# A change to a kernel

A Trainium2 kernel in raw Bass. Each change is traced through the code before it is run; then its result is given, and at the end why.

## The inputs

From the reference program:

~~~python
D_MODEL = 1024
BATCH = 1
SEQ = 1024
DEPTH = 1
DEC_BATCH = 8
DEC_SEQ = 1
PAST_LEN = 8192
PAGE_SIZE = 128
MIX_WIDTH = D_MODEL
SSM_WIDTH = MIX_WIDTH // 2
CONV_WIDTH = MIX_WIDTH - SSM_WIDTH
SSM_GROUP = 16
N_SSM_GROUPS = SSM_WIDTH // SSM_GROUP
SSM_STATE = 64
CONV_K = 3
CONV_HEADS = 8
D_FF = 2816
IN_PROJ_WIDTH = SSM_WIDTH + 3 * CONV_WIDTH
EPS = 1e-6
DT_MIN = 1e-3
DT_MAX = 1e-1
kernel_name = "hymba_s5_shortconv_macaron_step"
~~~

The reference program's inputs, by name, type and shape:

~~~text
x_prompt: float32 [1, 1024, 1024]
x_sample: float32 [8, 1, 1024]
state_ssm_re: float32 [1, 8, 32, 64]
state_ssm_im: float32 [1, 8, 32, 64]
state_conv: float32 [1, 8, 2, 512]
ffn1_norm: float32 [1, 1024]
ffn1_w_gate: float32 [1, 1024, 2816]
ffn1_w_up: float32 [1, 1024, 2816]
ffn1_w_down: float32 [1, 2816, 1024]
mix_norm: float32 [1, 1024]
w_in: float32 [1, 1024, 2048]
ssm_lambda_re: float32 [1, 32, 64]
ssm_lambda_im: float32 [1, 32, 64]
ssm_log_dt: float32 [1, 32]
ssm_b_re: float32 [1, 32, 64, 16]
ssm_b_im: float32 [1, 32, 64, 16]
ssm_c_re: float32 [1, 32, 16, 64]
ssm_c_im: float32 [1, 32, 16, 64]
ssm_d: float32 [1, 512]
ssm_w_glu: float32 [1, 512, 512]
ssm_b_glu: float32 [1, 512]
conv_w: float32 [1, 3, 512]
w_out: float32 [1, 1024, 1024]
ffn2_norm: float32 [1, 1024]
ffn2_w_gate: float32 [1, 1024, 2816]
ffn2_w_up: float32 [1, 1024, 2816]
ffn2_w_down: float32 [1, 2816, 1024]
final_norm: float32 [1024]
~~~

## The kernel

This version passes the check below. Parts that the changes do not touch are left out, as marked.

~~~python
from contextlib import ExitStack
import numpy as np
import concourse.bass as bass
from concourse import mybir
F32 = mybir.dt.float32
F32R = mybir.dt.float32r
ALU = mybir.AluOpType
ACT = mybir.ActivationFunctionType
P = 128
D = 1024
DC = D // P
SEQ = 1024
DEC = 8
S8 = 8
NK = SEQ // S8
NT = SEQ + DEC
TB = 3
TW = NT // TB
QW = TW // 4
NPAIR = TB * DC // 2
XN = TB * DC
FF = 2816
NF = FF // P
W = 512
WC = W // P
# ... lines 26 to 28 left out
NS = 64
# ... lines 30 to 32 left out
YC = DEC + NK
# ... lines 34 to 40 left out
        self.slot, self.before = slot, before
# ... lines 42 to 47 left out
    def weigh(name, slot, times=1):
        weights[name] = (slot, loaded[slot])
        loaded[slot] += times
    def add(name, slot, weighted=False, times=1, weights_in=None):
# ... lines 52 to 59 left out
    for j, slot in enumerate((2, 1, 0, 1)):
# ... lines 61 to 83 left out
UNITS, WEIGHTS = plan()
# ... lines 85 to 91 left out
DOWN1, DOWNC, DOWNS = 0, NF, NF + WC
TILES = TB * DC
# ... lines 94 to 100 left out
PASSES = 2 * PAIRS2
A11, A12, A21, A22, S1, S2, S3, S4 = range(8)
B13, B23, B11, B21, B22, T1, T2, T3, T4 = range(9)
PRODUCTS = {"V1a": (A11, B13, "v", True, False), "V1b": (A12, B23, "v", False, True),
            "M1": (A11, B11, "x", True, True), "M2": (A12, B21, "y", True, True),
            "M6": (S2, T2, "x", True, True), "M5": (S1, T1, "v", True, True),
            "M7": (S3, T3, "x", True, True), "V2a": (A21, B13, "y", True, False),
            "M3": (S4, B22, "v", True, True), "M4": (A22, T4, "x", True, True),
# ... lines 109 to 132 stand in the diff
    q, r = divmod(n, 6)
    return TB - 1 - r // 2, 2 * q + r % 2
TILE_AFTER = [1 + 43 * n // TILES for n in range(TILES)]
def hybrid_trunk(nc, a, o):
    ctx = ExitStack()
    def sb(name, shape, dt=F32, stack=ctx):
        return stack.enter_context(nc.sbuf_tensor(name, shape, dt))
    def sem(name):
        return ctx.enter_context(nc.semaphore(name))
    def dram(name, shape):
        return nc.dram_tensor(name, shape, F32, kind="Internal").ap()
    with ctx:
# ... lines 145 to 153 left out
        RAW = sb("RAW", [P, 3, D])
# ... lines 155 to 158 left out
        S = sb("S", [P, NT])
        T = sb("T", [P, NT])
# ... lines 161 to 175 left out
        XD = sb("XD", [DEC, D], F32, st)
# ... lines 177 to 180 left out
        T2RAW = sb("T2RAW", [P, 4, TW], F32, st)
        sb("over_HH", [P, 2 * NT - 4 * TW], F32, st)
        st2 = ExitStack()
        B12 = sb("B12", [P, 4, TW], F32, st2)
# ... lines 185 to 212 left out
        AST = [sb(f"AST{n}", [P, 512], F32, st) for n in range(2)]
# ... lines 214 to 238 left out
        X = sb("X", [P, S8, D], F32, st)
# ... lines 240 to 263 left out
        UH, UL, UR = [None] * 8, [None] * 8, [None] * 8
# ... lines 265 to 289 left out
        def xh(u):
            return XHM[:, u] if u < 6 else XHX[:, u - 6]
        def xl(u):
            return XLM[:, u] if u < 6 else XLX[:, u - 6]
        def xr(u):
            return XRM[:, u] if u < 6 else XRX[:, u - 6]
# ... lines 296 to 299 left out
        AB = [[PAIRS[0][:, 0:512], PAIRS[0][:, 512:1024], PAIRS[2][:, 0:512]],
              [PAIRS[1][:, 0:512], PAIRS[1][:, 512:1024], PAIRS[2][:, 512:1024]]]
        DB = [ctx.enter_context(nc.psum_tensor(f"bank_down{b}", [P, 512], F32)) for b in range(2)]
# ... lines 303 to 315 left out
        gate_done = sem("gate_done")
# ... lines 317 to 327 left out
        xn_tmp = sem("xn_tmp")
# ... lines 329 to 368 left out
        small_out = sem("small_out")
        st_out = sem("st_out")
        gf_in = sem("gf_in")
        out_done = sem("out_done")
        y_out = [sem(f"y_out_{n}") for n in range(4)]
        a_in = [sem(f"a_in_{k}") for k in range(4)]
        s_made = sem("s_made")
        u_hi = sem("u_hi")
        unit_ready = [sem(f"unit_ready_{k}") for k in range(8)]
        xu_hi = sem("xu_hi")
        t_made = sem("t_made")
        xu_ready = [sem(f"xu_ready_{u}") for u in range(9)]
        products = sem("products")
        copied = sem("copied")
        summed = sem("summed")
        silu_done = sem("silu_done")
        h_raw = sem("h_raw")
# ... lines 386 to 393 left out
        block = ctx.enter_context(nc.Block())
# ... lines 395 to 400 left out
        BANK = [{"x": AB[g][0], "y": AB[g][1], "v": AB[g][2]} for g in range(2)]
        def gated(block):
            return (S, T)[block[0]][:, cols(block[1])]
# ... lines 404 to 441 left out
        def take(eng, unit, bank=0):
# ... lines 443 to 462 left out
        def _(sp):
            def load(slot, n, src):
                if not (isinstance(n, int) and n == 0):
                    sp.wait_ge(w_split[slot], n)
                dst = RAW[:, slot, :]
                if len(src.shape) == 3:
                    dst = dst.rearrange("p (c m) -> p c m", m=P)[:, 0:src.shape[1]]
# ... lines 470 to 535 left out
            for j in range(WC):
                q = slice(4 * j, 4 * j + 4)
                sp.dma_start(T0[:, q], T0D[:, q]).then_inc(y_tab[j], 16)
                for g2 in range(2):
                    half = slice(g2 * NS, (g2 + 1) * NS)
# ... lines 541 to 568 left out
            for j in range(2, WC):
                load_named(("glu", j))
                load(2, DOWNS + j - 1, down_rows(a["w_out"][0], j - 1))
            load(*WEIGHTS["last_s"], down_rows(a["w_out"][0], 3))
            wide = [a[name][0].rearrange("(c p) m -> p c m", p=P) for name in ("ffn2_w_gate", "ffn2_w_up")]
            def load_unit(t, k):
# ... lines 575 to 612 stand in the diff
                        sp.wait_ge(xn_tmp, 3 * XN)
                    load_quarter(4 * p)
                if t + 2 < PASSES:
                    load_unit(t + 2, A21)
                if g == 0:
                    load_quarter(4 * p + 1)
                    load_quarter(4 * p + 2)
# ... lines 620 to 626 stand in the diff
                sp.wait_ge(out_done, n + 1)
                if s < S8:
                    sp.dma_start(y_rows[:, s, :], OUT[:, n % 4, :]).then_inc(y_out[n % 4], 16)
# ... lines 630 to 634 left out
        def _(pe):
            def product3(out, wh, wl, xh, xl, first, last):
                pe.matmul(out, wh, xh, start=first, stop=False)
                pe.matmul(out, wh, xl, start=False, stop=False)
                return pe.matmul(out, wl, xh, start=False, stop=last)
# ... lines 640 to 643 left out
            def down_tile(d, par, tb, j):
                slot = down_weights(d)[0]
                out, free = down_bank(d, DC * tb + j)
                if isinstance(d, int) and d == 0 and tb == 0 and j < 2:
                    pe.wait_ge(par_free, 3)
                elif isinstance(free, Unit):
                    pe.wait_ge(banks_free[free.slot], free.full(2))
                else:
                    pe.wait_ge(down_free, free)
# ... lines 653 to 663 left out
            def project(unit, weight, xh=XH, xl=XL, k=DC, x_wait=None, down=None):
                slot, number = weight
# ... lines 666 to 683 left out
            def project_two(units, weights, k, after):
                for tb in range(TB):
                    for unit in units:
                        bank_wait(unit, tb)
                    for group in (((0, 1),) if k > 0 and tb < TB - 1 else ((0,), (1,))):
                        if tb == 0:
                            for n in group:
                                slot, number = weights[n]
# ... lines 692 to 704 left out
            def norm_sums(free, k, pairs):
                for m in pairs:
                    tb, n = divmod(m, DC // 2)
                    if n == 0:
                        pe.wait_ge(banks_free[free.slot], free.full(tb))
                    pe.wait_ge(acc_done, NPAIR * (k - 1) + m + 1)
                    for q in range(4):
                        last = pe.matmul(AB[1][tb][0:QW, TW + q:TW + q + 1], pair_of(k, m)[:, q * QW:(q + 1) * QW],
                                         ONES[:, 0:1], start=n == 0 and q == 0, stop=n == DC // 2 - 1 and q == 3)
                    last.then_inc(sums_done, 1)
            def norm_spread(k, tb):
                n = TB * (k - 1) + tb
                pe.wait_ge(rcp_done, n + 1)
                for q in range(4):
                    last = pe.matmul(AB[1][tb][:, q * QW:(q + 1) * QW], RQ[:, n, q:q + 1].broadcast_to([QW, P]),
                                     IDENT[0:QW, 0:QW], start=True, stop=True)
                last.then_inc(spread_full, 1)
            def last_down(d, free, k):
                down_start(d)
                for tb in range(TB):
                    pe.wait_ge(h_ready, 3 * d + tb + 1)
                    for j in range(DC):
                        down_tile(d, d % 2, tb, j)
                        if tb == 1 and j == 0:
                            norm_sums(free, k, (0, 1))
                        if tb == 1 and j == 4:
                            norm_sums(free, k, (2, 3))
                        if tb == 2 and j == 0:
                            norm_spread(k, 0)
# ... lines 734 to 743 stand in the diff
                project_two((ug, uu), (WEIGHTS["gate" + which], FIRST_UP[which]), k, after)
                if between is not None:
                    between()
# ... lines 747 to 756 left out
            def keep_clock(bank, times):
                for n in range(times):
                    pe.transpose(bank[:, (n % 4) * P:(n % 4 + 1) * P], IDENT[:, :], IDENT[:, :])
# ... lines 760 to 771 left out
            def x_spread(s):
                m = P if s < S8 else DEC
                bank, earlier = x_bank(s)
# ... lines 775 to 802 left out
            after = last_down(DOWN1 + NF - 1, UNITS["up1"].at(NF - 1), 1)
# ... lines 804 to 835 left out
            for c in range(WC):
# ... lines 837 to 839 left out
                if c == 0:
                    keep_clock(DB[0], 60)
                    pe.wait_ge(u_in, 16 * 10)
                    for n, items in enumerate(V_BANKS):
                        unit, b = UNITS[("v", n // 3)], n % 3
                        bank_wait(unit, b)
                        for q, i in enumerate(items):
                            ri, g = divmod(i, GP)
                            for g2 in range(2):
                                half = slice(g2 * NS, (g2 + 1) * NS)
# ... lines 850 to 890 left out
            for j in range(WC):
                if j >= 2:
                    pe.wait_ge(down_free, TILES * (DOWNS + j - 2) + 20)
                project(UNITS[("glu", j)], WEIGHTS[("glu", j)], ZH, ZL, WC, x_wait=zw if j == 0 else None)
                if j >= 1:
# ... lines 896 to 905 stand in the diff
                pe.wait_ge(dq_ready, 4 * p + q + 1)
                pe.wait_ge(h_split, len(BLOCKS) * p + 6 - tb)
                at = TILES * p + n
                if at >= 2:
                    pe.wait_ge(pair_free, at - 1)
                hi, lo, _ = quarter(4 * p + q)
                out = DB[at % 2][:, 0:TW]
                for x in range(2):
# ... lines 914 to 970 stand in the diff
                m = NK if s < S8 else DEC
                for c in range(DC):
# ... lines 973 to 975 left out
            for n in range(TILES):
# ... lines 977 to 984 left out
        def _(act):
            def split_hi(slot, n, k=DC, unit=None, down=None):
# ... lines 987 to 991 left out
                act.activation(WH[:, slot, 0:k * P], RAW[:, slot, 0:k * P], ACT.Copy).then_inc(w_hi[slot], 1)
            def h_hi(d, par, tb, wait):
                act.wait_ge(*wait)
                if not (isinstance(d, int) and d < 2):
                    act.wait_ge(down_full, TILES * (d - 1))
                act.activation(HH[:, par, cols(tb)], T[:, cols(tb)], ACT.Copy).then_inc(hi_done, 1)
            def upper(k, i):
                tb, c = divmod(i, DC)
                act.wait_ge(xn_tmp, XN * k + i + 1)
                act.activation(XH[:, c, cols(tb)], ring(i), ACT.Copy).then_inc(xn_hi, 1)
            def spread(n, columns, src):
                act.wait_ge(spread_full, n + 1)
                act.activation(R[:, columns], src, ACT.Copy).then_inc(spread_free, 1)
            def x_upper(i, u):
# ... lines 1006 to 1014 stand in the diff
                    if t == 0:
                        act.wait_ge(gate_done, TB * WC)
# ... lines 1017 to 1025 stand in the diff
                        i = DC * tb + c
                        act.wait_ge(down_free, TILES * d + DC * tb + c + 1)
                        if i >= 6:
# ... lines 1029 to 1043 left out
                if k == 2:
                    act.wait_ge(unit_ready[A21], 1)
                    act.wait_ge(unit_ready[A22], 1)
# ... lines 1047 to 1069 left out
            def ffn(which, down):
                ug, uu = UNITS["gate" + which], UNITS["up" + which]
                wg, wu = GATE[which], UP[which]
                def silu(f, blocks=range(TB)):
                    for tb in blocks:
                        act.wait_ge(banks_full[0], ug.at(f).full(tb))
                        if not (isinstance(f, int) and f == 0):
                            act.wait_ge(banks_free[1], uu.at(f - 1).full(tb))
                        else:
                            take(act, ug, tb)
                            wait_xn(act, 0 if down == 0 else 2)
                        act.activation(S[:, cols(tb)], AB[0][tb][:, 0:TW], ACT.Silu).then_inc(banks_free[0], 1)
# ... lines 1082 to 1117 left out
            def x_rms(s):
                src, m = (X[:, s, :], P) if s < S8 else (XD[:, :], DEC)
# ... lines 1120 to 1162 left out
            def next_split(name):
                i = WEIGHTED.index(name)
                slot, number = WEIGHTS[name]
# ... lines 1166 to 1168 left out
            for j in range(WC):
                unit = UNITS[("u", j)]
                dst = (S, T)[j % 2]
# ... lines 1172 to 1183 left out
            for n in range(12):
# ... lines 1185 to 1190 left out
                else:
                    if n == 8:
                        act.wait_ge(disc_p, 5)
                    src = AB[unit.slot][b][0:32, :].rearrange("p (g n) -> p g n", n=P)
# ... lines 1195 to 1206 left out
            for c in range(WC):
# ... lines 1208 to 1220 left out
                if c == 0:
                    act.wait_ge(xs_zero, 1)
                    for n, items in enumerate(V_BANKS):
# ... lines 1224 to 1226 left out
                        src = AB[vu.slot][b][:, 0:len(items) * YC].rearrange("p (q n) -> p q n", n=YC)
# ... lines 1228 to 1255 left out
            act.activation(VO[:, :], AB[unit.slot][0][0:16, :], ACT.Copy).then_inc(banks_free[unit.slot], 3)
# ... lines 1257 to 1259 left out
            for tb in range(TB):
                for j in range(WC):
# ... lines 1262 to 1264 left out
                    act.activation(ZH[:, j, cols(tb)], ZT[:, j, cols(tb)], ACT.Copy).then_inc(z_hi, 1)
            split_hi(2, DOWNS, down=DOWNS - 1)
            for j in range(WC):
                unit = UNITS[("glu", j)]
                for tb in range(TB):
                    act.wait_ge(banks_full[unit.slot], unit.full(tb))
                    if j > 0:
                        act.wait_ge(gate_done, 3 * (j - 1) + tb + 1)
# ... lines 1273 to 1275 left out
                for tb in range(TB):
                    h_hi(DOWNS + j, j % 2, tb, (gate_done, 3 * j + tb + 1))
                if j < 2:
                    next_split(("glu", j + 2))
                if j == 3:
# ... lines 1281 to 1290 stand in the diff
                act.wait_ge(dq_in[quarter_slot(n)], 16 if n == 4 * PAIRS2 - 1 else 16 * (n // 3 + 1))
                act.activation(quarter(n)[0][:, :], quarter(n)[2][:, :], ACT.Copy).then_inc(dq_hi, 1)
            def silu(t, name, bank, block):
                act.wait_ge(products, products_after(t, name))
                act.activation(gated(block), BANK[0][bank][:, 0:TW], ACT.Silu).then_inc(silu_done, 1)
            def silu_sum(t, name, block):
                act.wait_ge(summed, sum_count(t, name))
                act.activation(gated(block), gated(block), ACT.Silu).then_inc(silu_done, 1)
            def copy_m1(t):
                act.wait_ge(products, products_after(t, "M1"))
                act.activation((gated, hidden)[t % 2]((0, 1)), BANK[t % 2]["x"][:, 0:TW], ACT.Copy).then_inc(copied, 1)
            def h_hi2(p, n):
# ... lines 1303 to 1334 stand in the diff
                    silu_sum(t, "C22", (1, 2))
                    unit_hi(t + 1, S3)
                    unit_hi(t + 1, A21)
                    quarter_hi(4 * p)
# ... lines 1339 to 1346 stand in the diff
                    if p >= 1:
                        act.wait_ge(pair_full, TILES * p)
                    h_hi2(p, 0)
                    copy_m1(t)
# ... lines 1351 to 1382 left out
        def _(dve):
            def f(t):
                return t.bitcast(F32)
# ... lines 1386 to 1414 left out
            def scaled(k, i):
                tb, c = divmod(i, DC)
                if k < 2 and i >= 6:
                    dve.wait_ge(*low_count(k, i - 6))
                dve.scalar_tensor_tensor(ring(i) if k < 2 else x_raw(i), HT[:, c, cols(tb)], GAIN[:, k, c:c + 1], R[:, cols(tb)], ALU.mult,
                                         ALU.mult).then_inc(xn_tmp, 1)
# ... lines 1421 to 1433 left out
            def norm(k, d, scale, splits=()):
# ... lines 1435 to 1461 left out
                def x_lower(i, u):
                    dve.wait_ge(xu_hi, i + 1)
                    dve.tensor_tensor(xl(u)[:, i % 4], x_raw(i), f(xh(u)[:, i % 4]), ALU.subtract).then_inc(xu_ready[u], 1)
                for i in range(3, DC):
# ... lines 1466 to 1472 stand in the diff
                    scaled(k, i)
# ... lines 1474 to 1502 stand in the diff
                def mul(n, tb):
                    if isinstance(n, int) and n == 0:
                        take(dve, uu, tb)
# ... lines 1506 to 1545 left out
            def parameters():
# ... lines 1547 to 1552 left out
                for ri in range(2):
                    dve.wait_ge(par_full, 2 + ri)
                    for g2 in range(2):
                        half = slice(g2 * NS, (g2 + 1) * NS)
                        src = DB[1 - ri][half, :].rearrange("p (g e c) -> p g e c", e=2, c=C16)[:, :, g2, :]
# ... lines 1558 to 1608 left out
            steps = [0]
# ... lines 1610 to 1702 left out
            def unit_lo(t, k):
                if k == A11:
                    dve.wait_ge(s_made, made_count(t, S3))
                if k == A12 or k == S2:
                    dve.wait_ge(s_made, made_count(t, S4))
                if k == S1:
                    dve.wait_ge(s_made, made_count(t, S2))
                dve.wait_ge(u_hi, hi_count(t, k))
                dve.tensor_tensor(UL[k][:, :], UR[k][:, :], f(UH[k][:, :]), ALU.subtract).then_inc(unit_ready[k], 1)
            def quarter_lo(n):
                dve.wait_ge(dq_hi, n + 1)
                hi, lo, raw = quarter(n)
                dve.tensor_tensor(lo[:, :], raw[:, :], f(hi[:, :]), ALU.subtract).then_inc(dq_ready, 1)
            def pair_add(p, n):
                tb, j = tile_of(p, n)
                at = TILES * p + n
                dve.wait_ge(pair_full, at + 1)
                dve.scalar_tensor_tensor(HT[:, j, cols(tb)], DB[at % 2][:, 0:TW], 0.5, HT[:, j, cols(tb)], ALU.mult, ALU.add
                                         ).then_inc(pair_free, 1)
# ... lines 1722 to 1728 stand in the diff
                dve.tensor_tensor(at(dst), BANK[t % 2][bank][:, 0:TW], at(block), ALU.add).then_inc(summed, 1)
            def u2_c11(t):
                combine(t, "U2", "M6", "x", (0, 1), (0, 2))
                combine(t, "C11", "M2", "y", (0, 1), (0, 1))
            def u3_c22_u4(t):
                combine(t, "U3", "M7", "x", (0, 2), (1, 1), "U2")
# ... lines 1735 to 1740 left out
            def mul(t, name, bank, block):
                p = t // 2
                dve.wait_ge(products, products_after(t, name))
                dve.wait_ge(silu_done, silu_count(p, block))
                dve.tensor_tensor(hidden(block), BANK[1][bank][:, 0:TW], gated(block), ALU.mult).then_inc(h_raw, 1)
            def mul_sum(t, name, block):
                p = t // 2
                dve.wait_ge(summed, sum_count(t, name))
                dve.wait_ge(silu_done, silu_count(p, block))
                dve.tensor_tensor(hidden(block), hidden(block), gated(block), ALU.mult).then_inc(h_raw, 1)
            def h_lo2(p, n):
                x, tb = BLOCKS[n]
# ... lines 1753 to 1772 stand in the diff
                        if name == "V2a":
                            unit_lo(t + 1, S1)
                            unit_lo(t + 1, A11)
                        if name == "M3":
                            c12(t)
                            unit_lo(t + 1, S3)
# ... lines 1779 to 1783 left out
                        if name == "V2b":
                            quarter_lo(4 * p + 1)
                    else:
                        if name == "V1b":
                            mul(t, "V1b", "v", (0, 0))
                        if name == "M2":
                            h_lo2(p, 0)
# ... lines 1791 to 1803 stand in the diff
                            h_lo2(p, 2)
                        if name == "M3":
                            c12(t)
                            mul_sum(t, "C12", (0, 2))
                            if more:
                                unit_lo(t + 1, S3)
# ... lines 1810 to 1844 left out
        def _(pool):
# ... lines 1846 to 1894 left out
            for ri, name in enumerate(("ssm_c_re", "ssm_c_im")):
                src = a[name][0].rearrange("(q g) c p -> (g c) q p", q=4)
# ... lines 1897 to 2031 left out
            def advance(dst, src, i, n):
# ... lines 2033 to 2037 left out
                pool.tensor_tensor(t2[:, 0], src[:, halves[1], :], power(i, 2, n, False), ALU.mult).then_inc(pool_step, 1)
# ... lines 2039 to 2055 left out
            for j in range(WC):
                for g2 in range(2):
                    pool.memset(CB[g2 * NS:(g2 + 1) * NS, 4 * j:4 * j + 4, :, 1 - g2, :], 0.0).then_inc(cb_zero, 1)
# ... lines 2059 to 2066 stand in the diff
                    ins = pool.tensor_tensor(UR[S1][:, :], AST[0][:, :], AST[1][:, :], ALU.add)
                elif k == S2:
                    pool.wait_ge(a_in[A11], 16 * (t + 1))
                    pool.wait_ge(s_made, made_count(t, S1))
                    ins = pool.tensor_tensor(UR[S2][:, :], UR[S1][:, :], UR[A11][:, :], ALU.subtract)
                elif k == S3:
                    ins = pool.tensor_tensor(UR[S3][:, :], UR[A11][:, :], AST[0][:, :], ALU.subtract)
                else:
                    pool.wait_ge(a_in[A12], 16 * (t + 1))
                    pool.wait_ge(s_made, made_count(t, S2))
                    ins = pool.tensor_tensor(UR[S4][:, :], UR[A12][:, :], UR[S2][:, :], ALU.subtract)
# ... lines 2078 to 2095 stand in the diff
                pool.wait_ge(xu_hi, i + 1)
                pool.tensor_tensor(xl(u)[:, i % 4], x_raw(i), xh(u)[:, i % 4].bitcast(F32), ALU.subtract
                                   ).then_inc(xu_ready[u], 1)
            for i in range(4, DC):
# ... lines 2100 to 2111 stand in the diff
                unit_lo(t, A22)
                unit_lo(t, S4)
_OUTS = [("y_prompt", (1, SEQ, D)), ("y_sample", (DEC, 1, D)), ("re_prompt", (1, 1, G, NS)), ("im_prompt", (1, 1, G, NS)),
# ... lines 2115 to 2129 left out
~~~

## The check

Each version is built for the chip and then run in the instruction-level simulator with its race detector on. The run must end, and the outputs must be finite and agree with the reference within bounds. A version can fail by a data race, a semaphore race, a deadlock, NaN or inf, wrong values, a read of memory that it has not written, or a refusal by the build. The simulator fills memory that was never written with NaN and refuses most reads of bytes that still belong to an earlier tile.

## Change 1, to the kernel above

~~~diff
--- before.py
+++ after.py
@@ -109,24 +109,38 @@
             "V2b": (A22, B23, "y", False, True)}
 SUMS = ["U2", "C11", "U3", "C22", "U4", "C12", "C21"]
 ORDER = ["V1a", "V1b", "M1", "M2", "M6", "M5", "M7", "V2a", "M3", "M4", "V2b"]
-FIRST_ORDER = ["V1a", "V1b", "V2a", "V2b", "M1", "M2", "M6", "M5", "M7", "M3", "M4"]
+PLAIN = [(0, 0, "v"), (1, 0, "y"), (0, 1, "x"), (1, 1, "v"), (0, 2, "y"), (1, 2, "x")]
+PLAIN_X = [(B13, B23), (B11, B21), (T2, B22)]
+PLAIN_ORDER = [(n + i, half) for n in (0, 2, 4) for half in range(2) for i in range(2)]
 BLOCKS = [(0, 0), (0, 1), (1, 2), (0, 2), (1, 1), (1, 0)]
-FIRST_BLOCKS = [(0, 0), (1, 0), (0, 1), (1, 2), (0, 2), (1, 1)]
+PLAIN_BLOCKS = [block[:2] for block in PLAIN]
 HI_ORDER = [A11, A12, S1, S2, S3, A21, S4, A22]
+PLAIN_HI = [A11, A12, A21, A22]
 MADE_ORDER = [S1, S2, S3, S4]
 OUT_ORDER = [6, 7, 8, 3, 4, 5, 0, 1, 2]
 def products_after(t, name):
-    return len(ORDER) * t + (FIRST_ORDER if t == 0 else ORDER).index(name) + 1
-def unit_used(t, unit):
-    return max(products_after(t, name) for name in ORDER if PRODUCTS[name][0] == unit)
+    return len(PLAIN_ORDER) + len(ORDER) * (t - 1) + ORDER.index(name) + 1
+def plain_after(n):
+    return PLAIN_ORDER.index((n, 1)) + 1
+def slot_used(t, slot):
+    if t == 0:
+        steps = [i + 1 for i, (n, half) in enumerate(PLAIN_ORDER) if slot_of(0, 2 * PLAIN[n][0] + half) == slot]
+        return max(steps) if steps else None
+    return max(products_after(t, name) for name in ORDER if PRODUCTS[name][0] == slot)
 def sum_count(t, name):
-    return len(SUMS) * t + SUMS.index(name) + 1
+    return len(SUMS) * (t - 1) + SUMS.index(name) + 1
 def silu_count(p, block):
-    return len(BLOCKS) * p + (FIRST_BLOCKS if p == 0 else BLOCKS).index(block) + 1
+    return len(BLOCKS) * p + (PLAIN_BLOCKS if p == 0 else BLOCKS).index(block) + 1
+def slot_of(t, unit):
+    return {A11: S3, A12: S4}.get(unit, unit) if t == 0 else unit
+def ready_count(t, unit):
+    return t + 1 if unit in (A21, A22, S3, S4) else t
 def hi_count(t, unit):
-    return len(HI_ORDER) * t + HI_ORDER.index(unit) + 1
+    if t == 0:
+        return PLAIN_HI.index(unit) + 1
+    return len(PLAIN_HI) + len(HI_ORDER) * (t - 1) + HI_ORDER.index(unit) + 1
 def made_count(t, unit):
-    return len(MADE_ORDER) * t + MADE_ORDER.index(unit) + 1
+    return len(MADE_ORDER) * (t - 1) + MADE_ORDER.index(unit) + 1
 def tile_of(p, n):
     if p == PAIRS2 - 1:
         return TB - 1 - n // DC, n % DC
@@ -575,38 +589,44 @@
                 p, g = divmod(t, 2)
                 f, first = 2 * p + k // 2, 4 * (k % 2)
                 if k < 2:
-                    dst = UR[k]
-                    if t > 0:
-                        sp.wait_ge(products, unit_used(t - 1, k))
+                    dst = UR[slot_of(t, k)]
+                    if t > 1:
+                        sp.wait_ge(products, slot_used(t - 1, k))
                 else:
                     dst = AST[k - 2]
                     if t > 0:
                         sp.wait_ge(unit_ready[k], t)
+                    if t > 1:
                         sp.wait_ge(s_made, made_count(t - 1, S3 if k == A21 else S1))
                 sp.dma_start(dst[:, :].rearrange("p (c m) -> p c m", m=P), wide[g][:, first:first + 4, f * P:(f + 1) * P]
                              ).then_inc(a_in[k], 16)
             def load_quarter(n):
                 p, q = divmod(n, 4)
                 if n == 4 * PAIRS2 - 1:
-                    sp.wait_ge(products, unit_used(PASSES - 1, S2))
+                    sp.wait_ge(products, slot_used(PASSES - 1, S2))
                 elif n >= 3:
                     sp.wait_ge(pair_full, 6 * (n - 2))
                 src = a["ffn2_w_down"][0][2 * p * P:(2 * p + 2) * P, 256 * q:256 * (q + 1)]
                 sp.dma_start(quarter(n)[2][:, :].rearrange("p (f m) -> p f m", f=2), src.rearrange("(f p) m -> p f m", p=P)
                              ).then_inc(dq_in[quarter_slot(n)], 16)
-            for k in (A11, A12, A21, A22):
-                load_unit(0, k)
+            load_unit(0, A21)
+            load_unit(0, A22)
+            load_unit(1, A11)
+            load_unit(1, A12)
             sp.wait_ge(small_out, 16 * 7)
+            sp.wait_ge(gate_done, TB * WC)
+            load_unit(0, A11)
+            load_unit(0, A12)
             sp.wait_ge(sums_done, 2 * NPAIR)
             load_unit(1, A21)
             load_unit(1, A22)
             for t in range(PASSES):
                 p, g = divmod(t, 2)
-                if t + 1 < PASSES:
+                if 1 < t + 1 < PASSES:
                     load_unit(t + 1, A11)
                 if g == 0 and p >= 1:
                     load_quarter(4 * p - 1)
-                if t + 1 < PASSES:
+                if 1 < t + 1 < PASSES:
                     load_unit(t + 1, A12)
                 if g == 0:
                     if p == 0:
@@ -620,7 +640,7 @@
                 if t + 2 < PASSES:
                     load_unit(t + 2, A22)
             load_quarter(4 * PAIRS2 - 1)
-            sp.wait_ge(products, unit_used(PASSES - 1, A12))
+            sp.wait_ge(products, slot_used(PASSES - 1, A12))
             sp.dma_start(GF[:, :], a["final_norm"].rearrange("(o d) -> o d", o=1).to_broadcast([P, D])).then_inc(gf_in, 16)
             y_rows = o["y_prompt"].rearrange("b (k s) d -> (b k) s d", s=S8)
             for n, s in enumerate(OUT_ORDER):
@@ -734,10 +754,12 @@
                             norm_sums(free, k, (4, 5))
                         if tb == 2 and j == 4:
                             norm_sums(free, k, (6, 7))
+                if k == 2:
+                    norm_sums(free, k, (8, 9))
+                    norm_spread(k, 1)
+                    return {}
                 norm_spread(k, 1)
                 norm_sums(free, k, (8, 9))
-                if k == 2:
-                    norm_sums(free, k, (10, 11))
                 return {(0, 1, 0): lambda: norm_sums(free, k, (10, 11)), (0, 1, 7): lambda: norm_spread(k, 2)}
             def ffn(which, down, k, after, between):
                 ug, uu = UNITS["gate" + which], UNITS["up" + which]
@@ -896,10 +918,13 @@
                     down_start(DOWNS + j - 1)
                     for tb in range(TB):
                         down_block(DOWNS + j - 1, (j - 1) % 2, tb)
-            after = last_down(DOWNS + 3, UNITS[("glu", 3)], 2)
+            last_down(DOWNS + 3, UNITS[("glu", 3)], 2)
             pe.wait_ge(down_free, TILES * (DOWNS + WC))
             pe.wait_ge(banks_free[0], UNITS[("glu", 2)].full(2))
             pe.wait_ge(banks_free[1], UNITS[("glu", 3)].full(2))
+            keep_clock(AB[0][0], 12)
+            norm_sums(UNITS[("glu", 3)], 2, (10, 11))
+            keep_clock(AB[0][0], 8)
             def pair_tile(p, n):
                 tb, j = tile_of(p, n)
                 q = j // 2
@@ -914,57 +939,69 @@
                     m = slice(256 * x + (j % 2) * P, 256 * x + (j % 2 + 1) * P)
                     last = product3(out, hi[:, m], lo[:, m], HH[:, x, cols(tb)], HL[:, x, cols(tb)], x == 0, x == 1)
                 last.then_inc(pair_full, 1)
+            for i, (n, half) in enumerate(PLAIN_ORDER):
+                f, tb, bank = PLAIN[n]
+                k, u = slot_of(0, 2 * f + half), PLAIN_X[tb][half]
+                pe.wait_ge(unit_ready[k], 1)
+                if half == 0 and n >= 3:
+                    pe.wait_ge(silu_done, n - 2)
+                for c in range(4):
+                    pe.wait_ge(xu_ready[u], c + 1)
+                    m = slice(c * P, (c + 1) * P)
+                    last = product3(BANK[0][bank][:, 0:TW], UH[k][:, m], UL[k][:, m], xh(u)[:, c], xl(u)[:, c],
+                                    half == 0 and c == 0, half == 1 and c == 3)
+                last.then_inc(products, 1)
+                if i == 1:
+                    norm_spread(2, 2)
             def product_wait(t, name):
                 p, g = divmod(t, 2)
-                if name == "V1a" and t >= 2:
+                if name == "V1a" and t == 2:
+                    pe.wait_ge(silu_done, len(PLAIN))
+                if name == "V1a" and t >= 3:
                     pe.wait_ge(summed, sum_count(t - 2, "C12"))
-                if name == "M1" and t >= 2:
+                if name == "M1" and t >= 3:
                     pe.wait_ge(summed, sum_count(t - 2, "C21"))
-                if name == "M2" and p >= 1:
-                    pe.wait_ge((silu_done, h_raw)[g], silu_count(p - 1, (1, 0)) if g == 0 else 6 * p)
-                if name == "M2" and t == 0:
-                    pe.wait_ge(silu_done, silu_count(0, (1, 0)))
+                if name == "M2" and g == 0 and p >= 2:
+                    pe.wait_ge(silu_done, silu_count(p - 1, (1, 0)))
+                if name == "M2" and g == 1 and p >= 1:
+                    pe.wait_ge(h_raw, 6 * p)
                 if name == "M6":
-                    pe.wait_ge(copied, t + 1)
+                    pe.wait_ge(copied, t)
                 if name == "M5":
                     pe.wait_ge((silu_done, h_raw)[g], silu_count(p, (0, 0)) if g == 0 else 6 * p + 1)
                 if name == "M7":
                     pe.wait_ge(summed, sum_count(t, "U2"))
-                if name == "V2a" and t > 0:
+                if name == "V2a":
                     pe.wait_ge(summed, sum_count(t, "C11"))
                 if name == "M3":
                     pe.wait_ge(summed, sum_count(t, "U4"))
                 if name == "M4":
                     pe.wait_ge(summed, sum_count(t, "U3"))
-            for t in range(PASSES):
+            for t in range(1, PASSES):
                 p, g = divmod(t, 2)
-                for i, name in enumerate(FIRST_ORDER if t == 0 else ORDER):
+                for i, name in enumerate(ORDER):
                     k, u, bank, first, final = PRODUCTS[name]
-                    pe.wait_ge(unit_ready[k], t + 1)
+                    pe.wait_ge(unit_ready[k], ready_count(t, k))
                     product_wait(t, name)
-                    if t == 0 and u >= B22:
-                        pe.wait_ge(xu_ready[u], 1)
+                    if t == 1 and u >= T1:
+                        pe.wait_ge(xu_ready[u], 5 if u == T2 else 1)
                     for c in range(4):
-                        if t == 0 and u < B22:
-                            pe.wait_ge(xu_ready[u], c + 1)
                         m = slice(c * P, (c + 1) * P)
                         last = product3(BANK[g][bank][:, 0:TW], UH[k][:, m], UL[k][:, m], xh(u)[:, c], xl(u)[:, c],
                                         first and c == 0, final and c == 3)
                         if c == 3:
                             last.then_inc(products, 1)
-                        if g == 0 and p >= 1:
+                        if g == 0:
                             for n in range(TILES):
                                 if TILE_AFTER[n] == 4 * i + c:
                                     pair_tile(p - 1, n)
-                    if t == 0 and name == "V1a":
-                        norm_spread(2, 2)
             p = PAIRS2 - 1
             def out_tile(n):
                 s = OUT_ORDER[n]
                 if n == 0:
                     pe.wait_ge(silu_done, 6 * PAIRS2)
                     pe.wait_ge(h_raw, 6 * PAIRS2)
-                    pe.wait_ge(summed, len(SUMS) * PASSES)
+                    pe.wait_ge(summed, len(SUMS) * (PASSES - 1))
                 if n >= 3:
                     pe.wait_ge(out_done, n - 2)
                 pe.wait_ge(pair_free, TILES * p + DC * (n // 3 + 1))
@@ -1006,9 +1043,10 @@
                 act.wait_ge(xn_tmp, 2 * XN + i + 1)
                 act.activation(xh(u)[:, i % 4], x_raw(i), ACT.Copy).then_inc(xu_hi, 1)
             def unit_hi(t, k):
+                slot = slot_of(t, k)
                 if k in (A11, A12):
                     act.wait_ge(a_in[k], 16 * (t + 1))
-                    src = UR[k]
+                    src = UR[slot]
                 elif k in (A21, A22):
                     act.wait_ge(a_in[k], 16 * (t + 1))
                     src = AST[k - 2]
@@ -1017,9 +1055,9 @@
                 else:
                     act.wait_ge(s_made, made_count(t, k))
                     src = UR[k]
-                if t > 0:
-                    act.wait_ge(products, unit_used(t - 1, k))
-                act.activation(UH[k][:, :], src[:, :], ACT.Copy).then_inc(u_hi, 1)
+                if t > 0 and slot_used(t - 1, k) is not None:
+                    act.wait_ge(products, slot_used(t - 1, k))
+                act.activation(UH[slot][:, :], src[:, :], ACT.Copy).then_inc(u_hi, 1)
             def norm(k, d, free_unit):
                 def squares(tb, first, last):
                     for c in range(first, last):
@@ -1281,10 +1319,7 @@
                     split_hi(*WEIGHTS["last_s"], unit=UNITS[("glu", 3)])
                 if 1 <= j < WC - 1:
                     split_hi(2, DOWNS + j, down=DOWNS + j - 1)
-                if j == 2:
-                    for k in (A11, A12, S1, S2):
-                        unit_hi(0, k)
-            for k in (S3, A21, S4, A22):
+            for k in PLAIN_HI:
                 unit_hi(0, k)
             norm(2, DOWNS + 3, [UNITS[("glu", 3)]])
             def quarter_hi(n):
@@ -1303,32 +1338,48 @@
                 x, tb = BLOCKS[n]
                 act.wait_ge(h_raw, 6 * p + n + 1)
                 act.activation(HH[:, x, cols(tb)], hidden(BLOCKS[n]), ACT.Copy).then_inc(h_high, 1)
+            def silu_plain(n):
+                f, tb, bank = PLAIN[n]
+                act.wait_ge(products, plain_after(n))
+                act.activation(gated((f, tb)), BANK[0][bank][:, 0:TW], ACT.Silu).then_inc(silu_done, 1)
+            def x_unit_hi(u, made):
+                act.wait_ge(t_made, made)
+                act.activation(xh(u), T2RAW[:, :, :] if u == T2 else xr(u), ACT.Copy).then_inc(xu_hi, 1)
             act.wait_ge(sums_done, 2 * NPAIR)
-            silu(0, "V1b", "v", (0, 0))
-            silu(0, "V2b", "y", (1, 0))
-            act.wait_ge(t_made, 1)
-            act.activation(xh(T1), xr(T1), ACT.Copy).then_inc(xu_hi, 1)
-            copy_m1(0)
+            silu_plain(0)
+            silu_plain(1)
+            for i in range(2 * DC, 2 * DC + 4):
+                x_upper(i, T2)
             for i in range(2 * DC + 4, XN):
                 x_upper(i, B22)
-            act.wait_ge(t_made, 2)
-            act.activation(xh(T2), T2RAW[:, :, :], ACT.Copy).then_inc(xu_hi, 1)
-            act.wait_ge(t_made, 3)
-            act.activation(xh(T3), xr(T3), ACT.Copy).then_inc(xu_hi, 1)
-            act.wait_ge(t_made, 4)
-            act.activation(xh(T4), xr(T4), ACT.Copy).then_inc(xu_hi, 1)
-            for t in range(PASSES):
+            silu_plain(2)
+            silu_plain(3)
+            x_unit_hi(T1, 2)
+            x_unit_hi(T4, 3)
+            unit_hi(1, A11)
+            unit_hi(1, A12)
+            unit_hi(1, S1)
+            x_unit_hi(T3, 4)
+            silu_plain(4)
+            unit_hi(1, S2)
+            unit_hi(1, S3)
+            silu_plain(5)
+            x_unit_hi(T2, 4)
+            unit_hi(1, A21)
+            quarter_hi(0)
+            unit_hi(1, S4)
+            unit_hi(1, A22)
+            quarter_hi(1)
+            for t in range(1, PASSES):
                 p, g = divmod(t, 2)
                 more = t + 1 < PASSES
                 if g == 0:
-                    if t > 0:
-                        act.wait_ge(h_raw, 6 * p)
-                        silu(t, "V1b", "v", (0, 0))
-                        copy_m1(t)
+                    act.wait_ge(h_raw, 6 * p)
+                    silu(t, "V1b", "v", (0, 0))
+                    copy_m1(t)
                     silu_sum(t, "C11", (0, 1))
                     unit_hi(t + 1, A11)
-                    if p >= 1:
-                        quarter_hi(4 * p - 1)
+                    quarter_hi(4 * p - 1)
                     unit_hi(t + 1, A12)
                     unit_hi(t + 1, S1)
                     unit_hi(t + 1, S2)
@@ -1339,8 +1390,7 @@
                     silu_sum(t, "C12", (0, 2))
                     silu_sum(t, "C21", (1, 1))
                     unit_hi(t + 1, S4)
-                    if t > 0:
-                        silu(t, "V2b", "y", (1, 0))
+                    silu(t, "V2b", "y", (1, 0))
                     unit_hi(t + 1, A22)
                     quarter_hi(4 * p + 1)
                 else:
@@ -1466,7 +1516,7 @@
                     scaled(k, i)
                     if i < 7:
                         x_lower(i - 3, B13)
-                    if i == 6:
+                    if i == 5:
                         reciprocal(2)
                 dve.wait_ge(spread_free, S8 + 1 + TB * (k - 1) + 2)
                 for i in range(DC, 2 * DC):
@@ -1474,29 +1524,24 @@
                     if DC + 1 <= i < DC + 5:
                         x_lower(i - 1, B11)
                 dve.wait_ge(spread_free, S8 + 1 + TB * (k - 1) + 3)
-                for i in range(2 * DC, 2 * DC + 4):
+                for i in range(2 * DC, XN):
                     scaled(k, i)
-                dve.wait_ge(xn_tmp, 2 * XN + 2 * DC + 4)
+                    if 2 * DC + 1 <= i < 2 * DC + 5:
+                        x_lower(i - 1, T2)
+                dve.wait_ge(xn_tmp, 3 * XN)
                 dve.wait_ge(xu_ready[B11], 4)
                 dve.tensor_tensor(xr(T1), B12[:, :, :], xr(T1), ALU.subtract).then_inc(t_made, 1)
-                for i in range(2 * DC + 4, XN):
-                    scaled(k, i)
-                dve.wait_ge(xn_tmp, 3 * XN)
                 dve.wait_ge(t_made, 1)
                 dve.tensor_tensor(T2RAW[:, :, :], xr(T3), xr(T1), ALU.subtract).then_inc(t_made, 1)
-                dve.wait_ge(xu_hi, 2 * DC + 1 + 4)
-                dve.tensor_tensor(xl(B22), xr(T3), f(xh(B22)), ALU.subtract).then_inc(xu_ready[B22], 1)
-                dve.wait_ge(xu_hi, 2 * DC + 1 + 5)
-                dve.tensor_tensor(xl(T2), T2RAW[:, :, :], f(xh(T2)), ALU.subtract).then_inc(xu_ready[T2], 1)
-                dve.wait_ge(xu_ready[B22], 1)
                 dve.wait_ge(t_made, 2)
-                dve.tensor_tensor(xr(T3), xr(T3), B12[:, :, :], ALU.subtract).then_inc(t_made, 1)
                 dve.wait_ge(xu_ready[B21], 4)
                 dve.tensor_tensor(xr(T4), xr(T4), T2RAW[:, :, :], ALU.subtract).then_inc(t_made, 1)
-                dve.wait_ge(xu_hi, 2 * DC + 1 + 6)
-                dve.tensor_tensor(xl(T3), xr(T3), f(xh(T3)), ALU.subtract).then_inc(xu_ready[T3], 1)
-                dve.wait_ge(xu_hi, 2 * DC + 1 + 7)
-                dve.tensor_tensor(xl(T4), xr(T4), f(xh(T4)), ALU.subtract).then_inc(xu_ready[T4], 1)
+                dve.wait_ge(xu_ready[B22], 4)
+                dve.tensor_tensor(xr(T3), xr(T3), B12[:, :, :], ALU.subtract).then_inc(t_made, 1)
+            def x_unit_lo(u, number):
+                dve.wait_ge(xu_hi, XN + number)
+                dve.tensor_tensor(xl(u), T2RAW[:, :, :] if u == T2 else xr(u), f(xh(u)), ALU.subtract
+                                  ).then_inc(xu_ready[u], 1)
             def ffn(which, down):
                 ug, uu = UNITS["gate" + which], UNITS["up" + which]
                 wg, wu = GATE[which], UP[which]
@@ -1722,7 +1767,7 @@
             def combine(t, name, product, bank, block, dst, after=None):
                 dve.wait_ge(products, products_after(t, product))
                 if after is None:
-                    dve.wait_ge(copied, t + 1)
+                    dve.wait_ge(copied, t)
                 else:
                     dve.wait_ge(summed, sum_count(t, after))
                 at = (gated, hidden)[t % 2]
@@ -1753,20 +1798,29 @@
                 dve.wait_ge(h_high, 6 * p + n + 1)
                 dve.tensor_tensor(HL[:, x, cols(tb)], hidden(BLOCKS[n]), f(HH[:, x, cols(tb)]), ALU.subtract
                                   ).then_inc(h_split, 1)
-            for t in range(PASSES):
+            x_unit_lo(T4, 2)
+            unit_lo(1, S1)
+            x_unit_lo(T3, 3)
+            unit_lo(1, S2)
+            unit_lo(1, A11)
+            unit_lo(1, S3)
+            x_unit_lo(T2, 4)
+            unit_lo(1, A12)
+            quarter_lo(0)
+            quarter_lo(1)
+            for t in range(1, PASSES):
                 p, g = divmod(t, 2)
                 more = t + 1 < PASSES
                 if g == 1 and p >= 1:
                     dve.wait_ge(pair_full, TILES * p)
                 for i, name in enumerate(ORDER):
                     if g == 0:
-                        if p >= 1:
-                            for n in range(TILES):
-                                if 4 * i <= TILE_AFTER[n] < 4 * i + 4:
-                                    pair_add(p - 1, n)
+                        for n in range(TILES):
+                            if 4 * i <= TILE_AFTER[n] < 4 * i + 4:
+                                pair_add(p - 1, n)
                         if name == "M6":
                             u2_c11(t)
-                        if name == "M5" and p >= 1:
+                        if name == "M5":
                             quarter_lo(4 * p - 1)
                         if name == "M7":
                             u3_c22_u4(t)
@@ -1791,13 +1845,12 @@
                         if name == "M6":
                             u2_c11(t)
                             mul_sum(t, "C11", (0, 1))
-                        if name == "M5":
-                            quarter_lo(4 * p + 2)
-                            h_lo2(p, 1)
                         if name == "M7":
                             u3_c22_u4(t)
                             mul_sum(t, "C22", (1, 2))
                         if name == "V2a":
+                            quarter_lo(4 * p + 2)
+                            h_lo2(p, 1)
                             if more:
                                 unit_lo(t + 1, S1)
                                 unit_lo(t + 1, A11)
@@ -2059,8 +2112,8 @@
             pool.wait_ge(cb_zero, 2 * WC)
             pool.wait_ge(conv_step, 10 * WC)
             def make(t, k):
-                if t > 0:
-                    pool.wait_ge(products, unit_used(t - 1, k))
+                if slot_used(t - 1, k) is not None:
+                    pool.wait_ge(products, slot_used(t - 1, k))
                 if k == S1:
                     pool.wait_ge(a_in[A21], 16 * (t + 1))
                     pool.wait_ge(a_in[A22], 16 * (t + 1))
@@ -2078,18 +2131,12 @@
                 ins.then_inc(s_made, 1)
             def unit_lo(t, k):
                 pool.wait_ge(u_hi, hi_count(t, k))
-                raw = AST[k - 2] if k in (A21, A22) else UR[k]
-                pool.tensor_tensor(UL[k][:, :], raw[:, :], UH[k][:, :].bitcast(F32), ALU.subtract).then_inc(unit_ready[k], 1)
-            make(0, S1)
-            make(0, S2)
-            unit_lo(0, S1)
+                slot = slot_of(t, k)
+                raw = AST[k - 2] if k in (A21, A22) else UR[slot]
+                pool.tensor_tensor(UL[slot][:, :], raw[:, :], UH[slot][:, :].bitcast(F32), ALU.subtract
+                                   ).then_inc(unit_ready[slot], 1)
             pool.wait_ge(gate_done, TB * WC)
-            make(0, S3)
-            unit_lo(0, A21)
-            make(0, S4)
-            unit_lo(0, A22)
-            pool.wait_ge(s_made, made_count(0, S4))
-            for k in (A11, A12, S2, S3, S4):
+            for k in PLAIN_HI:
                 unit_lo(0, k)
             norm(2)
             def x_lower(i, u):
@@ -2100,12 +2147,16 @@
                 x_lower(i, B23)
             for i in range(DC + 4, 2 * DC):
                 x_lower(i, B21)
-            pool.wait_ge(xu_hi, 2 * DC + 1)
-            pool.wait_ge(t_made, 2)
+            make(1, S1)
+            make(1, S2)
+            for i in range(2 * DC + 4, XN):
+                x_lower(i, B22)
+            pool.wait_ge(xu_hi, XN + 1)
             pool.tensor_tensor(xl(T1), xr(T1), xh(T1).bitcast(F32), ALU.subtract).then_inc(xu_ready[T1], 1)
             for t in range(1, PASSES):
-                make(t, S1)
-                make(t, S2)
+                if t > 1:
+                    make(t, S1)
+                    make(t, S2)
                 make(t, S3)
                 unit_lo(t, A21)
                 make(t, S4)
~~~

### Trace

1. Hunks in order.
- Constants and counters: FIRST_ORDER goes. Pass pair 0 becomes a plain product list (PLAIN, PLAIN_ORDER). `slot_of` maps A11→S3 and A12→S4 for t=0. `products`, `summed`, `s_made`, `u_hi` and `unit_ready` counts change.
- SP: `load_unit` writes `UR[slot_of(t, k)]`. Load order is now (0,A21), (0,A22), (1,A11), (1,A12), then after waits (0,A11), (0,A12); `a_in[k]` is still incremented by 16.
- SP final wait renamed. PE: `last_down` for k=2 reordered, `keep_clock` added on AB[0][0], plain product loop, changed product waits, main loop from t=1.
- ACT: `unit_hi` by slot, `PLAIN_HI`, prologue with `silu_plain` and `x_unit_hi`, loop from 1.
- DVE: norm 2 tail, `x_unit_lo`, prologue, `combine` count, `quarter_lo` and `h_lo2` moved to V2a.
- Pool: `make` and `unit_lo` by slot, the t=0 makes gone, B22 lowers moved here.

2. Plain counters. PLAIN_ORDER is (0,0),(1,0),(0,1),(1,1),(2,0),(3,0),(2,1),(3,1),(4,0),(5,0),(4,1),(5,1): 12 increments of `products`. `slot_used(0, ·)` gives S3=9, A21=10, S4=11, A22=12, others None. `plain_after` gives 4 for n=1 and 12 for n=5. `products_after(1,"V1a")` = 12+0+0+1 = 13, right after the plain steps. Closed.

3. `u_hi`. ACT runs PLAIN_HI (1 to 4), then in the prologue A11, A12, S1, S2, S3, A21, S4, A22 for t=1. `hi_count(1, k)` = 4 + index + 1, in that very HI_ORDER, so 5 to 12. Closed.

4. `unit_ready`. Pool's t=0 lowers increment slots S3, S4, A21, A22 once. For t=1 all eight gain one, so S3, S4, A21, A22 reach 2 and A11, A12, S1, S2 reach 1. `ready_count(1, ·)` asks 2 and 1. For t=2 it asks 3 and 2. Closed.

5. Does Pool or ACT overwrite a plain slot too early? `make(1, S3)` waits products 9 before writing `UR[S3]`; `unit_hi(1, S3)` does likewise before `UH[S3]`. Product 9 follows `unit_ready[S3]`, which follows the high and low reads of the raw unit. S4 waits 11. A21 reloads of AST wait `unit_ready[A21]` 1. Closed.

6. `a_in`. The SP queue now issues, for A11:
`load_unit(1, A11)` with `dst = UR[slot_of(1, 0)]` = UR[A11]; `if t > 1` is false, so there is no wait, and it raises `a_in[0]` by 16.
Later, after `sp.wait_ge(small_out, 16 * 7)` and `sp.wait_ge(gate_done, TB * WC)`, `load_unit(0, A11)` writes UR[S3] and raises the same `a_in[0]` by 16, to 32.
A12 is the same, with UR[A12], UR[S4] and `a_in[1]`.

7. Question: which load does the t=0 reader wait for? `unit_hi(0, A11)` has `act.wait_ge(a_in[k], 16 * (t + 1))`, that is 16, and then reads `src = UR[slot]` = UR[S3]. The load of pass 1, issued first, can bring `a_in[0]` to 16 by itself. The count meant for the (0,A11) load is met by the (1,A11) load, whose bytes are in UR[A11].

8. Does some other wait order the read after the (0,A11) data? ACT comes out of the glu loop, where `h_hi(DOWNS + 3, ...)` waits `gate_done` up to 12. SP waits the same `gate_done` 12 and only then issues the load. So ACT and the transfer start from the same event. Between them ACT has the `HH` activation and one `split_hi` of `last_s`, neither waiting on `a_in`. Later `a_in[0]` waits come after the read: Pool's `make(1, S2)` asks 32. `act.wait_ge(gate_done, TB * WC)` at t=0 is about gate_done, which does not cover the transfer. Nothing orders the read with the DMA.

9. Is the pair of increments itself ordered? SP waits on no `a_in` between its two loads, and no engine awaits the first one before the second is issued. The Trainium skill (DMA: Bandwidth & Descriptors) states that two DMAs in flight sharing one semaphore can let a wait pass early because the other's engine completions fill the count, and that completion is not FIFO per issuing engine. So the wait for 16 may be met by the first load, by the second, or by a mix of both. That is a wait that different increments can meet. In the former code each later `a_in[0]` load waited for `products` of the previous pass, which follows the previous wait, so increments and waits were ordered.

10. Consequence for data: ACT may read UR[S3] while or before the transfer writes it. The wait comes ahead of the read, and the increment of the (0,A11) load is unordered with that wait. The same fault occurs for A12 with UR[S4]. A21 and A22 keep pass order: (0,A21) and then (1,A21) after `unit_ready[A21]` 1, hence no mix-up.

11. Remaining places, briefly. X-unit numbering: ACT makes T1, T4, T3, T2, and waits are XN+1, +2, +3, +4 in that order. `t_made` runs T1=1, T2RAW=2, T4=3, T3=4, as the ACT waits ask. `xh(T2)` first holds tiles 16..19, is used by plain step 10, and is rewritten after `silu_plain(5)`, which waits products 12. `xu_ready[T2]` reaches 4 and then 5, as t=1 asks.

12. PSUM. Plain n=3 reuses bank v after `silu_done` 1, n=4 bank y after 2, n=5 bank x after 3. V1a of t=2 waits `silu_done` 6, which covers x, y and v of group 0. `copied` counts from t=1 as 1. `summed` totals 7·(PASSES−1). No cycle is visible: PE step 9 needs only `silu_done` 2, while Pool's `make(1, S3)` awaits step 9.

13. Weighing. The counters and bank reuse hold. The reordered loads on `a_in[A11]` and `a_in[A12]` do not: the wait for 16 is open to the wrong load on every schedule, and the unordered read of UR[S3] follows from it. The semaphore fault is met at the wait, before the data access; a report as a data race is the near alternative. The forecast is a semaphore race.

Verdict before the run: it fails with a semaphore race (chance of passing: 4 in 100).

### Result

The version failed with a semaphore race.

~~~text
SemaphoreRace: Activation (I-11964) waits for semaphore $199 a_in_0 >= 16, which can be met by SP (I-266) (incremented it to 16) and also by SP (I-270) (incremented it to 32): on hardware the wait may pass after either.
~~~

## Trying a fix

Steps 6 and 7 found this: SP's I-266 is likely the pass 1 A11 load reaching 16, and I-270 the pass 0 load reaching 32. Requiring 32 of pass 0 A11 and A12 counts both loads.

~~~diff
--- before.py
+++ after.py
@@ -1046,5 +1046,5 @@
                 slot = slot_of(t, k)
                 if k in (A11, A12):
-                    act.wait_ge(a_in[k], 16 * (t + 1))
+                    act.wait_ge(a_in[k], 16 * (max(t, 1) + 1))
                     src = UR[slot]
                 elif k in (A21, A22):
~~~

Pass 0 and pass 1 readers of A11 and A12 now all wait for 32, which needs both loads in whatever order they land. The third load waits for the products of pass 1, behind those readers. No cycle is seen: SP issues both loads before sums_done, needing only small_out and gate_done. The remaining risk is a fault in the moved DVE and Pool work or in left-out lines that the first message hid. Chance of passing: 80 in 100.

The patched version passed the check.

The run confirms that a wait for 32 on the A11 and A12 loads removes the semaphore race, and that no second fault was hidden from the check; the patched version was not run on a chip. The patch cures the fault and keeps the new load order. It gives up little: the pass 0 read now also waits for the pass 1 load, which was issued earlier. No other place needs mending.

## Why change 1 failed

The message reports a wait for 16 that either of two increments can meet. When loads share a semaphore, the increment of a load that a wait does not count is safe only when it is ordered after the wait or after the increments that the wait counts, and here it was ordered after neither. A wait for the count of both loads counts both increments, so their order no longer matters. Before the change each later A11 or A12 load waited for `products` of the previous pass, behind the earlier wait.

A chip could be harmed (not run): `gate_done` 12 starts the load but does not show its arrival, so ACT could copy old or partly written bytes of `UR[S3]`.

The trace in hindsight. The trace's forecast was right. Steps 6 and 7 decided it, and step 9 added why nothing separates the two increments.

Step 1 is false where it says that pass pair 0 becomes the plain list: `PLAIN_ORDER` replaces pass 0 alone, and pass 1 of that pair stays in the main loop.

Step 12 is false where it says "PE step 9 needs only `silu_done` 2": step 9 is (4, 0), which also waits `unit_ready[S3]` for 1 and `xu_ready[T2]` for 1 to 4. The passing patched version, with that loop unchanged, shows that the build and simulator meet no cycle.

Step 10's unordered read of `UR[S3]` and `UR[S4]` is the same fault seen from the data. The patched version lacks it, since a count of 32 on `a_in[k]` includes the full 16 of the pass 0 load.

To carry over. When a change reorders loads that share one semaphore, recount each awaited value. Check that it counts the load whose buffer is read, and that every increment it does not count is ordered after the wait or after the increments it counts.
